# Rework of the per-head GLA schedule: small decay tiles repacked, sample queries copied out, and normalisation and gating reordered among the projection tiles

A Trainium2 kernel in Tile, reviewed for correctness before it was run.

## The reference

~~~python
import jax, jax.numpy as jnp
from jax import lax
import numpy as np
D_MODEL = 2048
BATCH = 1
SEQ = 512
DEPTH = 2
DEC_BATCH = 1
DEC_SEQ = 64
PAST_LEN = 128
CHUNK = 64
N_MIXERS = 2
N_GLA_LAYERS = (DEPTH + 1) // 2
N_CONV_LAYERS = DEPTH // 2
GLA_HEADS = 4
GLA_DK = D_MODEL // 2
GLA_DV = D_MODEL
GLA_DK_HEAD = GLA_DK // GLA_HEADS
GLA_DV_HEAD = GLA_DV // GLA_HEADS
GATE_RANK = 16
GATE_NORM = 16.0
GLA_IN = 2 * GLA_DK + 2 * GLA_DV + GATE_RANK
CONV_DIM = D_MODEL
CONV_WIDTH = 31
CONV_PAD = CONV_WIDTH - 1
CONV_IN = 3 * CONV_DIM
EPS = 1e-6
kernel_name = 'hybrid_gla_conformer_stream_step'
def _rmsnorm(x, g):
    x32 = x.astype(jnp.float32)
    y = x32 * lax.rsqrt(jnp.mean(x32 * x32, axis=-1, keepdims=True) + EPS)
    return (y * g.astype(jnp.float32)).astype(x.dtype)
def _layernorm(x, g, b):
    x32 = x.astype(jnp.float32)
    mu = jnp.mean(x32, axis=-1, keepdims=True)
    xc = x32 - mu
    y = xc * lax.rsqrt(jnp.mean(xc * xc, axis=-1, keepdims=True) + EPS)
    return (y * g.astype(jnp.float32) + b.astype(jnp.float32)).astype(x.dtype)
def _gla_recurrence(q, k, v, loga, s0):
    B, L, H, _ = q.shape
    dv = v.shape[-1]
    c = CHUNK if L >= CHUNK else L
    n = L // c
    def to_chunks(t):
        return t.reshape(B, n, c, H, t.shape[-1]).transpose(1, 0, 3, 2, 4)
    mask = jnp.tril(jnp.ones((c, c), dtype=bool))
    def step(S, inp):
        qc, kc, vc, ac = inp
        b = jnp.cumsum(ac, axis=-2)
        b_last = b[:, :, -1:, :]
        qe = qc * jnp.exp(b)
        ke = kc * jnp.exp(-b)
        att = jnp.where(mask, jnp.einsum('bhtd,bhsd->bhts', qe, ke), 0.0)
        o = jnp.einsum('bhts,bhsv->bhtv', att, vc) + jnp.einsum('bhtd,bhdv->bhtv', qe, S)
        kd = kc * jnp.exp(b_last - b)
        S = jnp.exp(b_last[:, :, 0, :])[..., None] * S + jnp.einsum('bhsd,bhsv->bhdv', kd, vc)
        return S, o
    S, o = lax.scan(step, s0, (to_chunks(q), to_chunks(k), to_chunks(v), to_chunks(loga)))
    o = o.transpose(1, 0, 3, 2, 4).reshape(B, L, H, dv)
    return o, S
def _gla_mixer(h, w_in, w_a2, b_a, g_norm, w_out, s0):
    B, L, _ = h.shape
    proj = h @ w_in
    q, k, v, r, a1 = jnp.split(
        proj, [GLA_DK, 2 * GLA_DK, 2 * GLA_DK + GLA_DV, 2 * GLA_DK + 2 * GLA_DV], axis=-1)
    loga = jax.nn.log_sigmoid((a1 @ w_a2 + b_a).astype(jnp.float32)) / GATE_NORM
    f32 = jnp.float32
    qh = q.astype(f32).reshape(B, L, GLA_HEADS, GLA_DK_HEAD) * (GLA_DK_HEAD ** -0.5)
    kh = k.astype(f32).reshape(B, L, GLA_HEADS, GLA_DK_HEAD)
    vh = v.astype(f32).reshape(B, L, GLA_HEADS, GLA_DV_HEAD)
    ah = loga.reshape(B, L, GLA_HEADS, GLA_DK_HEAD)
    o, s = _gla_recurrence(qh, kh, vh, ah, s0.astype(f32))
    o = o * lax.rsqrt(jnp.mean(o * o, axis=-1, keepdims=True) + EPS)
    o = o.reshape(B, L, GLA_DV) * g_norm.astype(f32)
    y = (o.astype(h.dtype) * jax.nn.silu(r)) @ w_out
    return y, s.astype(s0.dtype)
def _conv_mixer(h, w_in, b_in, conv_w, conv_b, ln_g, ln_b, w_out, buf):
    proj = h @ w_in + b_in
    a, ga, z = jnp.split(proj, [CONV_DIM, 2 * CONV_DIM], axis=-1)
    u = a * jax.nn.sigmoid(ga)
    u_ext = jnp.concatenate([buf.astype(u.dtype), u], axis=1)
    c = lax.conv_general_dilated(
        u_ext, conv_w[:, None, :], window_strides=(1,), padding='VALID',
        dimension_numbers=('NWC', 'WIO', 'NWC'), feature_group_count=CONV_DIM) + conv_b
    c = _layernorm(c, ln_g, ln_b)
    y = (jax.nn.silu(c) * jax.nn.silu(z)) @ w_out
    return y, u_ext[:, -CONV_PAD:, :]
def _trunk(x, gla_states, conv_bufs, norm_g, final_norm_g, gla_w_in, gla_w_a2, gla_b_a,
           gla_norm_g, gla_w_out, conv_w_in, conv_b_in, conv_w, conv_b, conv_ln_g,
           conv_ln_b, conv_w_out):
    new_gla, new_conv = [], []
    for i in range(DEPTH):
        h = _rmsnorm(x, norm_g[i])
        j = i // N_MIXERS
        if i % N_MIXERS == 0:
            y, s = _gla_mixer(h, gla_w_in[j], gla_w_a2[j], gla_b_a[j], gla_norm_g[j],
                              gla_w_out[j], gla_states[j])
            new_gla.append(s)
        else:
            y, s = _conv_mixer(h, conv_w_in[j], conv_b_in[j], conv_w[j], conv_b[j],
                               conv_ln_g[j], conv_ln_b[j], conv_w_out[j], conv_bufs[j])
            new_conv.append(s)
        x = x + y
    return _rmsnorm(x, final_norm_g), jnp.stack(new_gla), jnp.stack(new_conv)
def setup_inputs(seed: int = 0) -> dict:
    key = jax.random.key(seed)
    ks = jax.random.split(key, 20)
    n = jax.random.normal
    f = jnp.float32
    return {
        'x_prompt': n(ks[0], (BATCH, SEQ, D_MODEL), f),
        'x_sample': n(ks[1], (DEC_BATCH, DEC_SEQ, D_MODEL), f),
        'state_gla': 0.5 * n(ks[2], (N_GLA_LAYERS, DEC_BATCH, GLA_HEADS, GLA_DK_HEAD, GLA_DV_HEAD), f),
        'state_conv': 0.5 * n(ks[3], (N_CONV_LAYERS, DEC_BATCH, CONV_PAD, CONV_DIM), f),
        'norm_g': 1.0 + 0.02 * n(ks[4], (DEPTH, D_MODEL), f),
        'final_norm_g': 1.0 + 0.02 * n(ks[5], (D_MODEL,), f),
        'gla_w_in': n(ks[6], (N_GLA_LAYERS, D_MODEL, GLA_IN), f) * D_MODEL ** -0.5,
        'gla_w_a2': n(ks[7], (N_GLA_LAYERS, GATE_RANK, GLA_DK), f) * GATE_RANK ** -0.5,
        'gla_b_a': 0.1 * n(ks[8], (N_GLA_LAYERS, GLA_DK), f),
        'gla_norm_g': 1.0 + 0.02 * n(ks[9], (N_GLA_LAYERS, GLA_DV), f),
        'gla_w_out': n(ks[10], (N_GLA_LAYERS, GLA_DV, D_MODEL), f) * GLA_DV ** -0.5,
        'conv_w_in': n(ks[11], (N_CONV_LAYERS, D_MODEL, CONV_IN), f) * D_MODEL ** -0.5,
        'conv_b_in': 0.02 * n(ks[12], (N_CONV_LAYERS, CONV_IN), f),
        'conv_w': n(ks[13], (N_CONV_LAYERS, CONV_WIDTH, CONV_DIM), f) * CONV_WIDTH ** -0.5,
        'conv_b': 0.02 * n(ks[14], (N_CONV_LAYERS, CONV_DIM), f),
        'conv_ln_g': 1.0 + 0.02 * n(ks[15], (N_CONV_LAYERS, CONV_DIM), f),
        'conv_ln_b': 0.02 * n(ks[16], (N_CONV_LAYERS, CONV_DIM), f),
        'conv_w_out': n(ks[17], (N_CONV_LAYERS, CONV_DIM, D_MODEL), f) * CONV_DIM ** -0.5,
    }
def reference(x_prompt, x_sample, state_gla, state_conv, norm_g, final_norm_g, gla_w_in,
              gla_w_a2, gla_b_a, gla_norm_g, gla_w_out, conv_w_in, conv_b_in, conv_w, conv_b,
              conv_ln_g, conv_ln_b, conv_w_out):
    gla0 = jnp.zeros((N_GLA_LAYERS, x_prompt.shape[0], GLA_HEADS, GLA_DK_HEAD, GLA_DV_HEAD),
                     state_gla.dtype)
    conv0 = jnp.zeros((N_CONV_LAYERS, x_prompt.shape[0], CONV_PAD, CONV_DIM), state_conv.dtype)
    y_prompt, gla_p, conv_p = _trunk(
        x_prompt, gla0, conv0, norm_g, final_norm_g, gla_w_in, gla_w_a2, gla_b_a, gla_norm_g,
        gla_w_out, conv_w_in, conv_b_in, conv_w, conv_b, conv_ln_g, conv_ln_b, conv_w_out)
    y_sample, gla_s, conv_s = _trunk(
        x_sample, state_gla, state_conv, norm_g, final_norm_g, gla_w_in, gla_w_a2, gla_b_a,
        gla_norm_g, gla_w_out, conv_w_in, conv_b_in, conv_w, conv_b, conv_ln_g, conv_ln_b,
        conv_w_out)
    return (y_prompt, y_sample, gla_p, conv_p, gla_s, conv_s)
_drawn_inputs = setup_inputs
def setup_inputs(seed=0):
    import zlib
    import numpy as np
    out = dict(_drawn_inputs(seed))
    spreads = {}
    factors = {'final_norm_g': 2.74,
     'gla_norm_g': 5.071,
     'conv_b': 4.683,
     'conv_ln_g': 7.686,
     'conv_ln_b': 8.0}
    for name, (base, spread) in spreads.items():
        noise = np.random.default_rng([zlib.crc32(name.encode()), seed]).standard_normal(out[name].shape)
        drawn = base * np.exp(spread * noise) if base else spread * noise
        out[name] = __import__('jax').numpy.asarray(drawn.astype(out[name].dtype))
    for name, factor in factors.items():
        out[name] = (out[name] * factor).astype(out[name].dtype)
    return out
~~~

## The kernel before

This version passed the check below.

Parts that the change does not touch are left out, as marked.

~~~python
from contextlib import nullcontext
import numpy as np
import concourse.bacc as _bacc
import concourse.bass as bass
import concourse.mybir as mybir
from concourse.bass_utils import run_bass_kernel_spmd
from concourse.masks import make_identity
from concourse.tile import TileContext
F32 = mybir.dt.float32
F32R = mybir.dt.float32r
AF = mybir.ActivationFunctionType
ALU = mybir.AluOpType
PSUM = bass.MemoryType.PSUM
P = 128
D = 2048
KT = 16
TP = 512
TS = 64
T = TP + TS
HT = T // 2
H = 4
DKH = 256
DVH = 512
RANK = 16
EPS = 1e-6
PRIO = 400
WARM = 9
SQ_EARLY = 4
SIDE = 7
ZB = 8
Z_AFTER = (7,)
GN = 16.0
W = 31
PAD = 30
UX = PAD + TP + PAD + TS
CW = UX - PAD
S_OFF = PAD + TP + PAD
PC_G0, PC_G1, PC_GF, PC_BA, PC_GN = 0, 16, 32, 48, 56
PC_BIN, PC_CB, PC_LG, PC_LB, PC_CW = 72, 120, 136, 152, 168
PC_A = PC_CW
PC_ST = PC_CW + 16 * W
PC_N = PC_ST + 16 * PAD
def emit(nc, tc, x, wg, wa1, wa2, wgo, wc, wco, par, s0, y, sp_out, ss_out, cv_out):
# ... lines 44 to 55 left out
    def pool(name, bufs=1, **kw):
        cm = tc.tile_pool(name=name, bufs=bufs, **kw)
# ... lines 58 to 67 left out
    def psum_pool(key, name, bufs):
        psum[key] = tc.tile_pool(name=name, bufs=bufs, space=PSUM)
# ... lines 70 to 77 left out
    pr = cp.tile([P, PC_N], F32, name="pr")
    ident = cp.tile([P, P], F32, name="ident")
    onesr = cp.tile([P, P], F32R, name="onesr")
    ones = onesr.bitcast(F32)
    eps = cp.tile([P, 1], F32, name="eps")
# ... lines 83 to 85 left out
    def tmp(name, w=T, dt=F32):
        return s2.tile([P, w], dt, tag="s2", name=name)
# ... lines 88 to 92 left out
    def load_raw(src, half, name, p=None, tag="raw"):
        raw = (p or wraw).tile([P, 8, P], F32, tag=tag, name=name)
        state["dma"] = nc.sync.dma_start(raw, src[:, half * 8 : half * 8 + 8, :])
        return raw
    def to_unit(i, raw, w=8, src=None):
        hi = whl.tile([P, 8, P], F32R, tag="whi", name=f"whi{i}")
        lo = whl.tile([P, 8, P], F32R, tag="wlo", name=f"wlo{i}")
# ... lines 100 to 107 left out
    def plain_chunk(i, src, half):
# ... lines 109 to 111 left out
        raw = wraw.tile([P, 8, P], F32, tag="raw", name=f"raw{i}")
        hi = whl.tile([P, 8, P], F32R, tag="whi", name=f"whi{i}")
        lo = whl.tile([P, 8, P], F32R, tag="wlo", name=f"wlo{i}")
# ... lines 115 to 121 left out
    def plan_pair(w1, w2):
# ... lines 123 to 129 left out
        def u1(i):
            r1 = d["r1"]
            d["r2"] = r2 = load_raw(w2, 0, f"rawx{i}", wx["p"], "rawx")
            t2 = wx["p"].tile([P, 4, P], F32, tag="t2", name=f"t2_{i}")
# ... lines 134 to 175 left out
    def mm_k(ps, hi, lo, kk, k):
        st, sp = k == 0, k == KT - 1
        for j in range(2):
            nc.tensor.matmul(ps[j], hi[:, kk, :], ah[k][:, j * HT : (j + 1) * HT],
                             start=st, stop=False)
        for j in range(2):
            nc.tensor.matmul(ps[j], hi[:, kk, :], al[k][:, j * HT : (j + 1) * HT],
                             start=False, stop=False)
        for j in range(2):
            nc.tensor.matmul(ps[j], lo[:, kk, :], ah[k][:, j * HT : (j + 1) * HT],
                             start=False, stop=sp)
    def mm_chunk(ps, ci, half):
# ... lines 188 to 190 left out
    def new_slot(k, name):
        a = slot.tile([P, T], F32R, tag=f"ah{k}", name=f"{name}h{k}")
        b = slot.tile([P, T], F32R, tag=f"al{k}", name=f"{name}l{k}")
        return a, b
    LEAD = 4
    rot = {"n": 0}
    def bank(name):
        return psb.tile([P, 512], F32, tag="bank", name=name)[:, :HT]
    def main_tile(name):
        rot["n"] += 1
        if pool_s[0] is not None and rot["n"] % 3 == 0:
            return [pool_s[0].tile([P, 512], F32, tag="main", bufs=2, name=f"{name}_{j}")[:, :HT] for j in range(2)]
# ... lines 203 to 220 left out
    def make_ops(src1, src2, name, engs, plain=False):
        tags = {"A11": 0, "S2": 2, "S3": 4, "S1": 6}
        ops.clear()
        def put(n, h, src):
            t = []
            for part in "hl":
                if n in tags:
                    t.append(slot.tile([P, T], F32R, tag=f"a{part}{tags[n] + h}", name=f"{name}{n}{part}{h}"))
                else:
                    tag = "S4" if n == "A21" else n
                    t.append(wx[tag].tile([P, T], F32R, tag=f"{tag}{part}{h}", name=f"{name}{n}{part}{h}"))
# ... lines 232 to 254 left out
    def prod(dst, n, unit, o, start, stop):
        hi, lo = unit
        for k in range(4):
            a, b = (x[:, k % 2, :] for x in ops[n][k // 2])
            for i, (w, v) in enumerate(((hi, a), (hi, b), (lo, a))):
                nc.tensor.matmul(dst, w[:, o + k, :], v, start=start and k == 0 and i == 0,
                                 stop=stop and k == 3 and i == 2, skip_group_check=True)
    def plain8(dst, unit, start, stop, js=(0, 1)):
        hi, lo = unit
        for k in range(8):
            for i, (w, v) in enumerate(((hi, ah[8 + k]), (hi, al[8 + k]), (lo, ah[8 + k]))):
                for j in js:
                    nc.tensor.matmul(dst[j], w[:, k, :], v[:, j * HT : (j + 1) * HT],
                                     start=start[j] and k == 0 and i == 0, stop=stop[j] and k == 7 and i == 2,
                                     skip_group_check=True)
    def run_pair(c, f1, f2, addend, evac):
        c11, c21, c12 = (bank(f"c{n}_{f1}") for n in ("11", "21", "12"))
        pb = pool_s[0].tile([P, 512], F32, tag="main", bufs=2, name=f"cb_{f1}")[:, :HT]
# ... lines 273 to 308 left out
    def prod8(dst, n, unit, first):
        hi, lo = unit
        for k in range(8):
            a, b = operand(n, k)
            for i, (w, v) in enumerate(((hi, a), (hi, b), (lo, a))):
                nc.tensor.matmul(dst, w[:, k, :], v, start=first and k == 0 and i == 0,
                                 stop=k == 7 and i == 2, skip_group_check=True)
    def run_full(c, f1, f2, func, done, middle=None):
        c11, c12, c21 = (bank(f"d{n}_{f1}") for n in ("11", "12", "21"))
        pb = pool_s[0].tile([P, 512], F32, tag="main", bufs=2, name=f"db_{f1}")[:, :HT]
# ... lines 319 to 347 left out
    def run_plain(c, f1, f2, addend, evac):
# ... lines 349 to 351 left out
        for n in range(2):
            hi, lo = ready.pop(c + n)
            for k in range(8):
                for i, (w, p) in enumerate(((hi, 0), (hi, 1), (lo, 0))):
                    for j in range(2):
                        a = ops[f"A{j + 1}{k // 4 + 1}"][k % 4 // 2][p][:, k % 2, :]
                        nc.tensor.matmul(pst[n][j], w[:, k, :], a, start=k == 0 and i == 0, stop=False,
                                         skip_group_check=True)
            ensure(c + 5 + n)
# ... lines 361 to 364 left out
    def col_sums(dst, sqs, c0, c1):
# ... lines 366 to 371 left out
        for i, (w, sq) in enumerate(mms):
            nc.tensor.matmul(dst, w, sq[:, c0:c1], start=(i == 0), stop=(i == len(mms) - 1))
    def parts(src, name):
        hi, lo = tmp(f"{name}h", dt=F32R), tmp(f"{name}l", dt=F32R)
# ... lines 376 to 378 left out
    def rstd_from(sqs, n, name, c0=0, c1=T):
        w = c1 - c0
        v = tmp(f"v_{name}", w)
        yv = stat.tile([P, w], F32, tag="rs", name=f"rs_{name}", bufs=2)
        t = tmp(f"t_{name}", w)
        mt = pool_a[0].tile([P, 2, 512], F32, tag="acc", name=f"m_{name}") if pool_s[0] is None else None
        for j in range(w // HT):
            if mt is None:
                m = pool_s[0].tile([P, 512], F32, tag="ms", bufs=2, name=f"m_{name}{j}")
# ... lines 388 to 436 left out
    def last_u0(i, f):
        raw = load_raw(wco[f], 0, f"raw{i}")
        to_unit(i, raw)
        dt = (wraw if f == 15 else wx["p"]).tile([P, 8, P], F32R, tag="raw" if f == 15 else "rawx", name=f"d{f}")
# ... lines 441 to 448 left out
    def page(i, shape, name, dt=F32):
        return sp.tile(shape, dt, tag=i if isinstance(i, str) else f"pg{i}", name=name)
# ... lines 451 to 456 left out
    a1r = s2.tile([P, KT, RANK], F32, tag="s2", name="a1r")
# ... lines 458 to 474 left out
    warm = px.tile([P, 512], F32, tag="ms", bufs=2, name="warm")
    for _ in range(WARM):
        nc.tensor.matmul(warm[:, :P], ones, ones, start=True, stop=True)
    a1w = [page(6 + n, [P, 8, 96], f"a1w{n}", F32R) for n in range(2)]
    for half, aw in enumerate(a1w):
# ... lines 480 to 483 left out
    ssq = stat.tile([P, T], F32, tag="ssq", name="ssq0")
# ... lines 485 to 506 left out
    for half in range(2):
        for k in range(8 * half, 8 * half + 8):
            for a in (ah[k], al[k]):
                for j in range(2):
                    nc.tensor.matmul(psA[j][:96], a1w[half][:, k % 8, :], a[:, j * HT : (j + 1) * HT],
                                     start=(k == 0 and a is ah[k]), stop=(k == KT - 1 and a is al[k]))
        for b in range(2):
# ... lines 514 to 516 left out
    sqs = [ssq, tmp("ssq0b")]
    for k in range(KT):
        with tc.issue_after(split15) if k >= SQ_EARLY else nullcontext():
            add_sq(sqs[k // 8], xk(k)[:, 0, :], k % 8 == 0, f"x{k}", nc.gpsimd if k < 8 else nc.vector)
    nc.vector.tensor_tensor(ssq, ssq, sqs[1], ALU.add)
    a3f = s2.tile([96, T], F32, tag="s2", name="a3f")
    a3 = page(10, [96, T], "a3s", F32R)
    for j in range(2):
        nc.scalar.activation(a3f[:, j * HT : (j + 1) * HT], psA[j][:96], AF.Copy)
    q0r = []
    for b in range(2):
        t = tmp(f"q0r{b}")
        for j in range(2):
            nc.scalar.activation(t[:, j * HT : (j + 1) * HT], ps0[b][j], AF.Copy)
        q0r.append(t)
    wa2r = page(8, [96, 1024], "wa2r")
    with tc.issue_after(group1):
        nc.sync.dma_start(wa2r, wa2)
        nc.sync.dma_start(pr[:, PC_A:], par[:, PC_A:])
    w2 = page(9, [96, 1024], "w2s", F32R)
    nc.vector.tensor_copy(w2[:64], wa2r[:64])
    nc.vector.tensor_copy(w2[64:], wa2r[64:])
    nc.vector.tensor_tensor(w2[64:], wa2r[64:], w2[64:].bitcast(F32), ALU.subtract)
    nc.sync.dma_start(w2d, w2.bitcast(F32))
    rstd0 = rstd_from([parts(ssq, "ssx")], float(D), "x")
    nc.vector.tensor_tensor(a3f, a3f, rstd0[:96, :], ALU.mult)
    nc.scalar.activation(a3, a3f, AF.Copy)
    nc.vector.tensor_tensor(a3[32:64], a3f[32:64], a3[32:64].bitcast(F32), ALU.subtract)
    nc.sync.dma_start(a3d, a3.bitcast(F32))
    def evac_scaled(ps, dst):
        for j in range(2):
            js = slice(j * HT, (j + 1) * HT)
            nc.vector.tensor_tensor(dst[:, js], ps[j], rstd0[:, js], ALU.mult)
    def evac_copy(ps, dst, func=AF.Copy):
        for j in range(2):
            nc.scalar.activation(dst[:, j * HT : (j + 1) * HT], ps[j], func)
    for b in range(2):
        nc.vector.tensor_tensor(q0r[b], q0r[b], rstd0, ALU.mult)
        nc.sync.dma_start(pd[gla_first[0][b]], q0r[b])
    def to_pd(evac):
        def f(b, ps):
            t = tmp(f"p{b}")
            evac(ps, t)
            nc.sync.dma_start(pd[b], t)
        return f
    state["cap"] = base_o + 1
    run_groups(gla_first[1:2], to_pd(evac_scaled), 4)
    for k in range(KT):
        xn = xk(k)[:, 0, :]
        nc.vector.scalar_tensor_tensor(xn, xn, col(PC_G0, k), rstd0, ALU.mult, ALU.mult)
        if k < 8 and k % 2:
            nc.sync.dma_start(xnd[k // 2], xk(k - 1, 2)[:, :, HT:])
        split(k, xn, "n")
    xa = [(v[:, :, :HT], w[:, :, :HT], v[:, :, HT:], w[:, :, HT:])
          for v, w in ((xk(2 * h, 2), xk(8 + 2 * h, 2)) for h in range(4))]
    pages = ((6, 7, 11), (8, 9, 10), (0, 3, 1), (4, 2, 5))
    sums8.update((n, []) for n in ("S2", "S3", "S4"))
    for h in range(4):
        a11, a12, a21, a22 = xa[h]
        sub = nc.vector.tensor_tensor
        sub(a22, a21, a22, ALU.add)
        sub(a21, a11, a21, ALU.subtract)
        sub(a11, a22, a11, ALU.subtract)
        sub(a12, a12, a11, ALU.subtract)
        for n, i, src in zip(sums8, pages[h], (a11, a21, a12)):
            t = page(i, [P, 2, 2, HT], f"{n}_{h}", F32R)
            nc.scalar.activation(t[:, 0], src, AF.Copy)
            nc.vector.tensor_tensor(t[:, 1], src, t[:, 0].bitcast(F32), ALU.subtract)
            sums8[n].append(t)
    def second_half(k, src):
        h, l = ah[k][:, HT:], al[k][:, HT:]
        nc.scalar.activation(h, src, AF.Copy)
        nc.vector.tensor_tensor(l, src, h.bitcast(F32), ALU.subtract)
    run_groups(gla_first[2:], to_pd(evac_copy), 10)
    for k in range(8):
        second_half(k, xa[k // 2][3][:, k % 2, :])
    def restore():
        for h in range(4):
            t = tmp(f"a21_{h}").rearrange("p (k t) -> p k t", k=2)
            nc.sync.dma_start(t, xnd[h])
            for k in range(2):
                second_half(2 * h + k, t[:, k, :])
    def psum_split(hi, lo, ps):
        nc.scalar.activation(hi, ps, AF.Copy)
        nc.vector.tensor_tensor(lo, ps, hi.bitcast(F32), ALU.subtract)
    def to_tok(src, dst, sample, name):
        pt = px.tile([P, 512], F32, tag="ms", bufs=2, name=f"pt{name}")
        for i in range(4):
            nc.tensor.transpose(pt[:, i * P : (i + 1) * P], src[:, i * P : (i + 1) * P], ident)
        psum_split(dst[0], dst[1], pt.rearrange("p (i c) -> p i c", i=4))
        pt = px.tile([P, 512], F32, tag="ms", bufs=2, name=f"pu{name}")
        nc.tensor.transpose(pt[:TS, :P], src[:, TP:T], ident)
        psum_split(sample[0], sample[1], pt[:TS, :P])
    def to_dram(b, t):
        nc.sync.dma_start(pd[b], t)
    def v_done(b, t):
        h, vt = b // 12, b % 12 - 4
        vs = [s2.tile([P, 4, P], F32R, tag="s2", name=f"v{b}_{n}") for n in range(2)]
        us = sp.tile([P, 2, P], F32R, tag="vs", name=f"vs{b}", bufs=2)
        to_tok(t, vs, (us[:TS, 0], us[:TS, 1]), f"v{b}")
        for n, u in enumerate(vs):
            dst = vd[h, n][:, :, vt * P : (vt + 1) * P]
            nc.sync.dma_start(dst[:, :4, :], u.bitcast(F32))
            nc.sync.dma_start(dst[:TS, 4, :], us[:TS, n].bitcast(F32))
    for i, (b, n) in enumerate(gla_pairs):
        run_full(base_p + 7 * i, b, b + 1, AF.Silu if n == "r" else AF.Copy, v_done if n == "v" else to_dram,
                 restore if i == len(gla_pairs) - 1 else None)
    sums8.clear()
    pools.pop().__exit__(None, None, None)
    big = pool("big", 1)
    gp = pool("gp")
    def load(b):
        t = tmp(f"ld{b}")
        nc.sync.dma_start(t, pd[b])
        return t
    hd = {}
    def decay(h):
        d = hd[h]
        a3, w2 = (tmp(f"{n}_{h}", dt=F32R) for n in ("a3", "w2"))
        nc.gpsimd.dma_start(a3[:96, :], a3d)
        nc.gpsimd.dma_start(w2[:96, : 2 * P], w2d[:, 2 * h * P : 2 * (h + 1) * P])
        c2 = gp.tile([P, 2, T], F32, tag="qk", name=f"c2_{h}", bufs=3)
        eq = gp.tile([P, 2, T], F32, tag="qk", name=f"eq{h}", bufs=3)
        for dt in range(2):
            f = 2 * h + dt
            for j in range(2):
                pz = px.tile([P, 512], F32, tag="ms", bufs=2, name=f"pz{f}_{j}")
                nc.tensor.matmul(pz[:, :HT], w2[:96, dt * P : (dt + 1) * P], a3[:96, j * HT : (j + 1) * HT],
                                 start=True, stop=True)
                nc.vector.tensor_scalar(eq[:, dt, j * HT : (j + 1) * HT], pz[:, :HT], col(PC_BA, f), -1.0,
                                        ALU.add, ALU.mult)
        nc.scalar.activation(c2, eq, AF.Abs)
        nc.scalar.activation(c2, c2, AF.Exp, scale=-1.0)
        nc.scalar.activation(c2, c2, AF.Ln, bias=1.0)
        nc.vector.scalar_tensor_tensor(eq, eq, 0.0, c2, ALU.max, ALU.add)
        for dt in range(2):
            for i in range(5):
                n = P if i < 4 else TS
                ts = slice(i * P, i * P + n)
                nc.vector.tensor_tensor_scan(c2[:, dt, ts], ones[:, :n], eq[:, dt, ts], 0.0, ALU.mult, ALU.add)
        sm = gp.tile([P, 2, 16], F32, tag="sm", name=f"sm{h}", bufs=2)
        km = gp.tile([P, 2, 5], F32, tag="km", name=f"km{h}", bufs=2)
        ee = gp.tile([P, 2, 6], F32, tag="ee", name=f"ee{h}", bufs=2)
        r = sm[:, :, 0:4]
        tt = sm[:, :, 4:8]
        m = sm[:, :, 8:13]
        nc.vector.tensor_copy(r, c2[:, :, 63:TP:P])
        nc.vector.tensor_copy(tt, c2[:, :, 127:TP:P])
        for i in (2, 1, 0):
            nc.vector.tensor_tensor(tt[:, :, i : i + 1], tt[:, :, i : i + 1], tt[:, :, i + 1 : i + 2], ALU.add)
        nc.vector.tensor_tensor(m[:, :, 0:4], r, tt, ALU.subtract)
        nc.vector.tensor_scalar(m[:, :, 4:5], c2[:, :, T - 1 : T], -1.0, None, ALU.mult)
        nc.scalar.activation(km, m, AF.Exp, scale=1.0 / GN)
        o = 0
        for i in range(3):
            nc.vector.tensor_tensor(ee[:, :, o : o + 3 - i], m[:, :, i + 1 : 4],
                                    m[:, :, i : i + 1].broadcast_to([P, 2, 3 - i]), ALU.subtract)
            o += 3 - i
        nc.scalar.activation(ee, ee, AF.Exp, scale=-1.0 / GN)
        for dt in range(2):
            cv = c2[:, dt, :TP].rearrange("p (i t) -> p i t", i=4)
            nc.vector.tensor_tensor(cv, cv, r[:, dt, :].unsqueeze(2).broadcast_to([P, 4, P]), ALU.subtract)
        nc.scalar.activation(eq, c2, AF.Exp, scale=-1.0 / GN)
        nc.scalar.activation(c2, c2, AF.Exp, scale=1.0 / GN)
        d.update(eq=eq, ek=c2, km=km, ee=ee)
    def qk(h, name, dt):
        t = load(blk(h, name, dt))
        e = hd[h]["eq" if name == "q" else "ek"][:, dt, :]
        nc.vector.scalar_tensor_tensor(e, t, DKH ** -0.5 if name == "q" else 1.0, e, ALU.mult, ALU.mult)
    def causal(ap, n):
        nc.gpsimd.affine_select(out=ap, in_=ap, compare_op=ALU.is_ge, fill=0.0, base=0,
                                pattern=[[1, n]], channel_multiplier=-1)
    def products(a, b):
        return ((a[0], b[0]), (a[0], b[1]), (a[1], b[0]))
    OFFS = [0, 512, 896, 1152, 1280]
    def attention(h):
        d = hd[h]
        q, k = d["eq"], d["ek"]
        att = [gp.tile([P, 1344], F32R, tag=f"at{n}", name=f"at{n}{h}") for n in ("hi", "lo")]
        eo = 0
        first = None
        for i in range(5):
            n = TP - i * P if i < 4 else TS
            w = min(n, P)
            pa = px.tile([P, 512], F32, tag="ms", bufs=2, name=f"pa{h}_{i}")
            for dt in range(2):
                ins = nc.tensor.matmul(pa[:w, :w], k[:, dt, i * P : i * P + w], q[:, dt, i * P : i * P + w],
                                 start=(dt == 0), stop=(dt == 1)).ins
                first = first or ins
            if i < 3:
                for dt in range(2):
                    qs = tmp(f"qs{h}_{i}{dt}")
                    nc.vector.tensor_tensor(
                        qs[:, : n - P].rearrange("p (j t) -> p j t", t=P),
                        q[:, dt, (i + 1) * P : TP].rearrange("p (j t) -> p j t", t=P),
                        d["ee"][:, dt, eo : eo + 3 - i].unsqueeze(2).broadcast_to([P, 3 - i, P]), ALU.mult)
                    nc.tensor.matmul(pa[:, P:n], k[:, dt, i * P : (i + 1) * P], qs[:, : n - P],
                                     start=(dt == 0), stop=(dt == 1))
                eo += 3 - i
            o = OFFS[i]
            psum_split(att[0][:w, o : o + n], att[1][:w, o : o + n], pa[:w, :n])
            for t in att:
                causal(t[:w, o : o + w], w)
        d["att"] = att
        kd = [gp.tile([P, 5, DKH], F32R, tag=f"kd{n}", name=f"kd{n}{h}") for n in ("hi", "lo")]
        for dt in range(2):
            kt = tmp(f"kd{h}{dt}")
            for i in range(5):
                n = P if i < 4 else TS
                nc.scalar.activation(kt[:, i * P : i * P + n], k[:, dt, i * P : i * P + n], AF.Copy,
                                     scale=d["km"][:, dt, i : i + 1])
            js = slice(dt * P, (dt + 1) * P)
            to_tok(kt, [t[:, :4, js] for t in kd], [t[:TS, 4, js] for t in kd], f"kd{h}{dt}")
        d["kd"] = kd
        return first
    def output(h):
        d = hd[h]
        q, att, v = d["eq"], d["att"], d["v"]
        d["s0"] = s0t = gp.tile([P, 2, DVH], F32, tag="s0", name=f"s0_{h}")
        nc.sync.dma_start(s0t, s0[:, 2 * h : 2 * h + 2, :])
        ob = big.tile([P, 4, T], F32, tag="big", name=f"o{h}")
        sq = stat.tile([P, T], F32, tag="ssq", name=f"osq{h}")
        pairs = products(v, att)
        first = None
        for vt in range(4):
            vc = slice(vt * P, vt * P + P)
            po = px.tile([P, 512], F32, tag="ms", bufs=2, name=f"po{h}{vt}")
            for i in range(4):
                for n, (a, b) in enumerate(pairs):
                    ins = nc.tensor.matmul(po[:, i * P : TP], a[:, i, vc], b[:, OFFS[i] : OFFS[i] + TP - i * P],
                                           start=(i == 0 and n == 0), stop=(i == 3 and n == 2),
                                           skip_group_check=True).ins
                    first = first or ins
            nc.scalar.activation(ob[:, vt, :TP], po, AF.Copy)
            po = px.tile([P, 512], F32, tag="ms", bufs=2, name=f"pq{h}{vt}")
            for dt in range(2):
                nc.tensor.matmul(po[:, :TS], s0t[:, dt, vt * P : (vt + 1) * P], q[:, dt, TP:T],
                                 start=(dt == 0), stop=False)
            for n, (a, b) in enumerate(pairs):
                nc.tensor.matmul(po[:, :TS], a[:TS, 4, vc], b[:TS, 1280:1344], start=False, stop=(n == 2))
            nc.vector.tensor_copy(ob[:, vt, TP:T], po[:, :TS])
            add_sq(sq, ob[:, vt, :], vt == 0, f"o{h}{vt}")
        d.update(o=ob, sq=sq)
        return first
    def norm(h):
        ob, sq = hd[h]["o"], hd[h]["sq"]
        rs = rstd_from([parts(sq, f"sso{h}")], float(DVH), f"o{h}")
        for vt in range(4):
            nc.vector.scalar_tensor_tensor(ob[:, vt, :], ob[:, vt, :], col(PC_GN, 4 * h + vt), rs,
                                           ALU.mult, ALU.mult)
    def states(h):
        d = hd[h]
        km, v, s0t = d["km"], d["v"], d["s0"]
        pairs = products(d["kd"], v)
        for dt in range(2):
            dc = slice(dt * P, (dt + 1) * P)
            for sample in range(2):
                ps = px.tile([P, 512], F32, tag="ms", bufs=2, name=f"pS{h}{dt}{sample}")
                tiles = [(4, TS)] if sample else [(i, P) for i in range(4)]
                for m, (i, r) in enumerate(tiles):
                    for n, (a, b) in enumerate(pairs):
                        nc.tensor.matmul(ps, a[:r, i, dc], b[:r, i, :], start=(m == 0 and n == 0),
                                         stop=(m == len(tiles) - 1 and n == 2))
                if sample:
                    nc.vector.scalar_tensor_tensor(s0t[:, dt, :], s0t[:, dt, :], km[:, dt, 4:5], ps,
                                                   ALU.mult, ALU.add)
                    nc.sync.dma_start(ss_out[:, 2 * h + dt, :], s0t[:, dt, :])
                else:
                    so = tmp(f"so{h}{dt}")
                    nc.scalar.activation(so[:, :DVH], ps, AF.Copy)
                    nc.sync.dma_start(sp_out[:, 2 * h + dt, :], so[:, :DVH])
    def rblk(h, vt, ps=None):
        if ps is None:
            t = load(blk(h, "r", vt))
        else:
            t = tmp(f"r{h}{vt}")
            evac_copy(ps, t, AF.Silu)
        ob = hd[h]["o"]
        (nc.vector if h == 3 else nc.gpsimd).tensor_tensor(ob[:, vt, :], ob[:, vt, :], t, ALU.mult)
        if h < 3:
            nc.sync.dma_start(spill[4 * h + vt], ob[:, vt, :])
    def start_head(h):
        hd[h] = {}
        decay(h)
    def scores(h):
        for n in "qk":
            for dt in range(2):
                qk(h, n, dt)
        return attention(h)
    def values(h):
        hd[h]["v"] = v = [gp.tile([P, 5, DVH], F32R, tag=f"v{n}", name=f"v{n}{h}") for n in ("hi", "lo")]
        for n in range(2):
            nc.gpsimd.dma_start(v[n][:, :4, :], vd[h, n][:, :4, :])
            nc.gpsimd.dma_start(v[n][:TS, 4, :], vd[h, n][:TS, 4, :])
    def gates(h):
        for vt in range(4 if h < 3 else 1):
            rblk(h, vt)
    def heads_evac(b, ps):
        if b > blk(3, "r", 0):
            rblk(3, b - blk(3, "r", 0), ps)
            return
        for j in range(2):
            t = gp.tile([P, HT], F32, tag="ev", name=f"p{b}_{j}", bufs=2)
            nc.scalar.activation(t, ps[j], AF.Silu if b >= blk(2, "r", 0) else AF.Copy)
            nc.sync.dma_start(pd[b][:, j * HT : (j + 1) * HT], t)
    def tile(i, ins=None):
        with tc.issue_after(ins) if ins is not None else nullcontext():
            run_groups(gla_last[i : i + 1], heads_evac, base_l + 2 * i)
    start_head(0)
    tile(0)
    values(0)
    for h in range(H):
        pa = scores(h)
        if h:
            norm(h - 1)
            gates(h - 1)
        if h < 3:
            start_head(h + 1)
        if h == 0:
            tile(1)
        tile(2 * h + 2, pa)
        po = output(h)
        states(h)
        if h < 3:
            values(h + 1)
            tile(2 * h + 3, po)
    norm(3)
    gates(3)
    tile(9, po)
    pools.pop().__exit__(None, None, None)
    big3 = pool("big3", 1)
    def big_tile(g, name):
        if g == 0:
            return big.tile([P, 4, T], F32, tag="big", name=name)
        return big3.tile([P, 4, T], F32, tag=f"big{g}", name=name)
    def pair_pools():
        wx["p"] = pool("sxw")
        wx["A12"] = pool("sxa")
        wx["A22"] = wx["S4"] = pool("sxb")
        state["cap"] = 1 << 30
    def close_pair_pools(cap):
        state["cap"] = cap
        for _ in range(3):
            pools.pop().__exit__(None, None, None)
    pair_pools()
    ug = []
    for g in range(3):
        t = big_tile(g + 1, f"u{g}")
        for j in (0, 2):
            k = 4 * g + j
            nc.sync.dma_start(t[:, j : j + 2, :], spill[k : k + 2].rearrange("k p t -> p k t"))
        ug.append(t)
    sums = make_ops(lambda h: ug[0][:, 2 * h : 2 * h + 2, :], lambda h: ug[1][:, 2 * h : 2 * h + 2, :], "u",
                    (nc.vector, nc.vector), True)
    for k in range(8, 12):
        split(k, ug[2][:, k - 8, :], "u")
    for k in range(12, 16):
        split(k, hd[3]["o"][:, k - 12, :], "u")
    x1b = {0: big_tile(0, "x1_0")}
    ssq1 = stat.tile([P, T], F32, tag="ssq", name="ssq1")
    def go_addend(f):
        xr = tmp(f"xr{f}")
        nc.sync.dma_start(xr, x[:, f, :])
        return xr
    def go_evac(f, ps, xr):
        if f % 4 == 0 and f:
            x1b[f // 4] = big_tile(f // 4, f"x1_{f}")
        d = x1b[f // 4][:, f % 4, :]
        for j in range(2):
            js = slice(j * HT, (j + 1) * HT)
            nc.vector.tensor_tensor(d[:, js], ps[j], xr[:, js], ALU.add)
        nc.sync.dma_start(x1d[f], d)
        add_sq(ssq1, d, f == 0, f"x1{f}")
    run_plain(base_o, 0, 1, go_addend, go_evac)
    sums()
    for f in range(2, 16, 2):
        if f == 14:
            state["cap"] = base_c + 4
        run_pair(base_o + 3 * f - 2, f, f + 1, go_addend, go_evac)
    close_pair_pools(base_co + 1)
    lp = pool("lp")
    lz = pool("lz")
    for f in range(16):
        scaled_split(f, x1b[f // 4][:, f % 4, :], col(PC_G1, f), "h1")
    rstd1 = rstd_from([parts(ssq1, "ss1")], float(D), "x1")
    psum_close("e")
    pa_ = psum_pool("a", "psa", 2)
    pool_s[0] = None
    pool_a[0] = pa_
    cst = lp.tile([P, 16, 2 * PAD], F32, tag="cst", name="cst")
    cb = {}
    csum = stat.tile([P, T], F32, tag="ssq", name="csum")
    sg = {}
    zt = {}
    ux = {}
    ln = {}
    def evac1(ps, dst):
        with tc.high_priority(offset=PRIO):
            for j in range(2):
                js = slice(j * HT, (j + 1) * HT)
                ins = nc.vector.tensor_tensor(dst[:, js], ps[j], rstd1[:, js], ALU.mult).ins
        return ins
    def conv(f):
        half = CW // 2
        u = ux[f]
        acc = pa_.tile([P, 2, 512], F32, tag="acc", name=f"acc{f}")
        a = acc[:, :, :half]
        if f % 4 == 0:
            cb[f // 4] = big_tile(f // 4, f"c_{f}")
        c = cb[f // 4][:, f % 4, :]
        def v3(ap):
            return ap.rearrange("p (h t) -> p h t", h=2)
        def cw(w):
            return col(PC_CW, f * W + w)
        nc.scalar.activation(a, v3(u[:, :CW]), AF.Identity, bias=col(PC_CB, f), scale=cw(0))
        side = None
        for w in range(1, 1 + SIDE):
            t = lp.tile([P, CW], F32, tag="side" if w == 1 else "prod", name=f"sd{f}_{w}")
            nc.scalar.activation(t, u[:, w : w + CW], AF.Copy, scale=cw(w))
            if side is None:
                side = t
            else:
                nc.gpsimd.tensor_tensor(side, side, t, ALU.add)
        for w in range(1 + SIDE, W - 1):
            nc.vector.scalar_tensor_tensor(a, v3(u[:, w : w + CW]), cw(w), a, ALU.mult, ALU.add)
            if w == W - 6 and SIDE:
                nc.vector.tensor_tensor(a, a, v3(side), ALU.add)
        w = W - 1
        for lo, hi, o in ((0, half, 0), (half, TP, half), (S_OFF - PAD, CW, TP)):
            b, p0 = (0, lo) if hi <= half else (1, lo - half)
            nc.vector.scalar_tensor_tensor(c[:, o : o + hi - lo], u[:, w + lo : w + hi], cw(w),
                                           acc[:, b, p0 : p0 + hi - lo], ALU.mult, ALU.add)
        if f == 0:
            nc.gpsimd.tensor_copy(csum, c)
        else:
            nc.gpsimd.tensor_tensor(csum, csum, c, ALU.add)
    def conv_evac(b, ps):
        f = b % 16
        if b < 16:
            u = lp.tile([P, UX], F32, tag="ux", name=f"ux{f}", bufs=3)
            ux[f] = u
            nc.gpsimd.memset(u[:, :PAD], 0.0)
            nc.scalar.activation(u[:, PAD + TP : S_OFF], pr[:, PC_ST + f * PAD : PC_ST + (f + 1) * PAD], AF.Copy)
            g = sg.pop(f)
            with tc.high_priority(offset=PRIO):
                for j in range(2):
                    nc.vector.tensor_tensor(ps[j], ps[j], rstd1[:, j * HT : (j + 1) * HT], ALU.mult)
                for j, lo, hi, o in ((0, 0, HT, PAD), (1, HT, TP, PAD + HT), (1, TP, T, S_OFF)):
                    nc.vector.scalar_tensor_tensor(u[:, o : o + hi - lo], ps[j][:, lo - j * HT : hi - j * HT],
                                                   col(PC_BIN, f), g[:, lo:hi], ALU.add, ALU.mult)
            nc.scalar.activation(cst[:, f, :PAD], u[:, TP : TP + PAD], AF.Copy)
            nc.scalar.activation(cst[:, f, PAD:], u[:, UX - PAD :], AF.Copy)
            conv(f)
            if f == 15:
                centre(0, 2)
        elif b < 32:
            t = tmp(f"g{f}")
            evac1(ps, t)
            nc.scalar.activation(t, t, AF.Sigmoid, bias=col(PC_BIN, 16 + f))
            sg[f] = t
        else:
            t = lz.tile([P, T], F32, tag="z", name=f"z{f}", bufs=ZB)
            ins = evac1(ps, t)
            nc.scalar.activation(t, t, AF.Silu, bias=col(PC_BIN, 32 + f))
            zt[f] = t
            if b == cin[cin.index(15) + 3]:
                with tc.issue_after(ins):
                    centre(2, 16)
# ... lines 985 to 990 left out
    def centre(f0, f1):
        if f0 == 0:
            nc.sync.dma_start(cv_out, cst)
            ln["mean"] = mean = stat.tile([P, T], F32, tag="rs", name="mean", bufs=2)
            m = pa_.tile([P, 2, 512], F32, tag="acc", name="mean_ps")
# ... lines 996 to 1002 left out
    def layernorm():
        sq = [stat.tile([P, T], F32, tag="ssq", name="csq0"), tmp("csq1")]
# ... lines 1005 to 1023 left out
    ssq2 = stat.tile([P, T], F32, tag="ssq", name="ssq2")
# ... lines 1025 to 1078 left out
def build():
    nc = _bacc.Bacc("TRN2", target_bir_lowering=False, num_devices=1)
    def inp(name, shape):
        return nc.dram_tensor(name, shape, F32, kind="ExternalInput").ap()
    def out(name, shape):
        return nc.dram_tensor(name, shape, F32, kind="ExternalOutput").ap()
# ... lines 1085 to 1107 left out
def kernel(x_prompt, x_sample, state_gla, state_conv, norm_g, final_norm_g, gla_w_in, gla_w_a2, gla_b_a,
# ... lines 1109 to 1135 left out
    return (
        np.ascontiguousarray(yt[:TP]).reshape(1, TP, D),
        np.ascontiguousarray(yt[TP:]).reshape(1, TS, D),
        stt("sp"),
        np.ascontiguousarray(cv[:PAD]).reshape(1, 1, PAD, D),
# ... lines 1141 to 1144 left out
~~~

## The change

The change releases the large decay/query buffer of a head as soon as its attention scores are done, by copying the 64 sample columns of the scaled queries into a small tile `qs` that `output` reads. To pay for that tile, `sm` drops to one slot and `km` and `ee` share one tile `ke`. With the queries freed early, each head's norm and output gating move into its own iteration, next to `output(h)` and `states(h)`, instead of trailing into the next head.

~~~diff
--- before.py
+++ after.py
@@ -653,11 +653,11 @@
             for i in range(5):
                 n = P if i < 4 else TS
                 ts = slice(i * P, i * P + n)
                 nc.vector.tensor_tensor_scan(c2[:, dt, ts], ones[:, :n], eq[:, dt, ts], 0.0, ALU.mult, ALU.add)
-        sm = gp.tile([P, 2, 16], F32, tag="sm", name=f"sm{h}", bufs=2)
-        km = gp.tile([P, 2, 5], F32, tag="km", name=f"km{h}", bufs=2)
-        ee = gp.tile([P, 2, 6], F32, tag="ee", name=f"ee{h}", bufs=2)
+        sm = gp.tile([P, 2, 13], F32, tag="sm", name=f"sm{h}")
+        ke = gp.tile([P, 2, 11], F32, tag="ke", name=f"ke{h}", bufs=2)
+        km, ee = ke[:, :, :5], ke[:, :, 5:]
         r = sm[:, :, 0:4]
         tt = sm[:, :, 4:8]
         m = sm[:, :, 8:13]
         nc.vector.tensor_copy(r, c2[:, :, 63:TP:P])
@@ -716,8 +716,10 @@
             o = OFFS[i]
             psum_split(att[0][:w, o : o + n], att[1][:w, o : o + n], pa[:w, :n])
             for t in att:
                 causal(t[:w, o : o + w], w)
+        d["qs"] = gp.tile([P, 2, TS], F32, tag="qs", name=f"qsm{h}")
+        nc.vector.tensor_copy(d["qs"], q[:, :, TP:])
         d["att"] = att
         kd = [gp.tile([P, 5, DKH], F32R, tag=f"kd{n}", name=f"kd{n}{h}") for n in ("hi", "lo")]
         for dt in range(2):
             kt = tmp(f"kd{h}{dt}")
@@ -730,9 +732,9 @@
         d["kd"] = kd
         return first
     def output(h):
         d = hd[h]
-        q, att, v = d["eq"], d["att"], d["v"]
+        q, att, v = d["qs"], d["att"], d["v"]
         d["s0"] = s0t = gp.tile([P, 2, DVH], F32, tag="s0", name=f"s0_{h}")
         nc.sync.dma_start(s0t, s0[:, 2 * h : 2 * h + 2, :])
         ob = big.tile([P, 4, T], F32, tag="big", name=f"o{h}")
         sq = stat.tile([P, T], F32, tag="ssq", name=f"osq{h}")
@@ -749,9 +751,9 @@
                     first = first or ins
             nc.scalar.activation(ob[:, vt, :TP], po, AF.Copy)
             po = px.tile([P, 512], F32, tag="ms", bufs=2, name=f"pq{h}{vt}")
             for dt in range(2):
-                nc.tensor.matmul(po[:, :TS], s0t[:, dt, vt * P : (vt + 1) * P], q[:, dt, TP:T],
+                nc.tensor.matmul(po[:, :TS], s0t[:, dt, vt * P : (vt + 1) * P], q[:, dt, :],
                                  start=(dt == 0), stop=False)
             for n, (a, b) in enumerate(pairs):
                 nc.tensor.matmul(po[:, :TS], a[:TS, 4, vc], b[:TS, 1280:1344], start=False, stop=(n == 2))
             nc.vector.tensor_copy(ob[:, vt, TP:T], po[:, :TS])
@@ -826,23 +828,20 @@
     tile(0)
     values(0)
     for h in range(H):
         pa = scores(h)
-        if h:
-            norm(h - 1)
-            gates(h - 1)
         if h < 3:
             start_head(h + 1)
         if h == 0:
             tile(1)
         tile(2 * h + 2, pa)
         po = output(h)
+        norm(h)
         states(h)
+        gates(h)
         if h < 3:
             values(h + 1)
             tile(2 * h + 3, po)
-    norm(3)
-    gates(3)
     tile(9, po)
     pools.pop().__exit__(None, None, None)
     big3 = pool("big3", 1)
     def big_tile(g, name):
~~~

## The check

The check is the build for the chip, then a run in the instruction-level simulator with its race detector on. The run must end, and the outputs must be finite and agree with the reference within bounds. The ways it can end:

A. it passes
B. a data race: two accesses to the same memory (SBUF, PSUM or DRAM) that nothing orders, a PSUM bank conflict among them
C. a semaphore race: a wait that different increments can meet, or an increment or clear that is not ordered with a wait and can change what the wait sees
D. deadlock or hang: instructions wait on each other for ever, whether the build finds the cycle, the simulator stops, or the run times out
E. NaN or inf turns up in an output or on the way
F. wrong values: finite, but they differ from the reference by more than the check allows
G. a read of memory that was never written or still holds another tile's data, or an access out of bounds
H. the build refuses the kernel: no space, an operand or instruction that the hardware rules do not allow, or a check of the builder such as low-precision accumulation
I. the chip stops the program with an error

## The review, before the run

**DRAM hand-over of the gate blocks (least trusted).** `gates(h)` calls `rblk`, which loads `pd[blk(h, "r", vt)]` for four `vt` (one for head 3). Those rows must already have been written by `run_full` or by a `tile(i)` call through `heads_evac`. Tile derives dependencies from code order, so a load emitted before the store does not wait for it.

- Old order: `gates(0)`, `gates(1)`, `gates(2)` followed tiles 0..3, 0..5, 0..7.
- New order: `gates(h)` precedes `tile(2 * h + 3, po)`, so they follow tiles 0..2, 0..4, 0..6.
- `gates(3)` follows tile 8 in both.

The question is what tile 7 produces. The definition of `gla_last` is not shown, but the passing version constrains it:

- `base_l + 2 * i` gives two chunks per tile. `gla_first[0]` has two blocks and the next group starts at chunk 4, so tiles 0..8 hold one block each.
- `heads_evac` applies Silu from `blk(2, "r", 0)` upward and a plain copy below. `h, vt = b // 12, b % 12 - 4` gives 12 blocks per head. Head 3 q/k would wrongly receive Silu, head 0/1 r would wrongly receive Copy, and v needs `v_done`. The legal contents are q/k of heads 0..2 and r of heads 2 and 3.
- Head 3 r1..r3 need `hd[3]["o"]`, which exists only after `output(3)`, so they belong to tile 9.
- Tile 8 runs after the old `gates(2)`, so it can only hold head 3 r0, which `gates(3)` reads.
- Tile 7 runs after `scores(2)`, so it cannot hold q/k of heads 0..2. Only a head 2 r block remains.

The new `gates(2)` therefore loads a head 2 r row before tile 7 stores it. Tile sees a read followed by a write and at most makes the store wait. The row was never written, so the simulator returns its NaN fill. That fill would go through `tensor_tensor(ob[:, vt, :], ob[:, vt, :], t, ALU.mult)` into `spill`, then the output projection. Heads 0 and 1 are safe: their r blocks need Silu, so they come from `gla_pairs` before the head loop.

**SBUF space.** `qs` adds 512 B per partition. With 32 B padding, `sm` goes from 256 to 128 and `km`+`ee` from 256 to 192, a net +320 B. The byte-level trimming suggests a tight budget, and several pool sizes are hidden. A build refusal is a real second risk.

**`sm`, one slot.** All readers are inside `decay(h)`. The next head's first write waits for them. Safe.

**`ke`, two slots.** `km[4]` is read last in `states(h)`. The third use is `start_head(h+2)`, emitted after `states(h)`. Columns 0..4 and 5..10 are disjoint and fully written before use. Safe.

**`qs`, one slot.** It is written in `attention(h)` and read by the sample matmul in `output(h)`. Head h+1 writes it later. Shapes agree: `[P, 2, 64]` from `q[:, :, TP:]`. The float32 values are copied unchanged. Safe.

**`qk`, three slots.** The last reader of `eq` is now in `attention`, which only shortens its life. Safe.

**`ob`, `ssq` and `rs`.** `big` has one slot. `norm(h)` and `gates(h)` finish with it before `output(h+1)` in code order, and the spill DMA is tracked. Safe.

**PSUM and deadlock.** `norm(h)` takes `ms` banks between `output` and `states`. Its inputs come only from earlier work, so no slot cycle appears. `tile(9, po)` still follows `norm(3)`.

**Numerics.** The arithmetic is unchanged apart from the early gate row.

A 4%, B 3%, C 1%, D 4%, E 30%, F 4%, G 42%, H 11%, I 1%.

Forecast: G

## The result

The version produced NaN or inf.

~~~text
NonfiniteError: pd_59 has 73728 nan elements, 100%
~~~

## The repair

A later version passed the same check. Against the failing version:

~~~diff
--- before.py
+++ after.py
@@ -831,22 +831,22 @@
         pa = scores(h)
         if h < 3:
             start_head(h + 1)
         if h == 0:
             tile(1)
         tile(2 * h + 2, pa)
         po = output(h)
         norm(h)
         states(h)
+        if h < 3:
+            tile(2 * h + 3, po)
+            values(h + 1)
         gates(h)
-        if h < 3:
-            values(h + 1)
-            tile(2 * h + 3, po)
     tile(9, po)
     pools.pop().__exit__(None, None, None)
     big3 = pool("big3", 1)
     def big_tile(g, name):
         if g == 0:
             return big.tile([P, 4, T], F32, tag="big", name=name)
         return big3.tile([P, 4, T], F32, tag=f"big{g}", name=name)
     def pair_pools():
         wx["p"] = pool("sxw")
~~~

## Why

**The fault.** The change moved `gates(h)` from the next trip into its own trip, ahead of the last projection tile of that trip:

`gates(h)`
`if h < 3:`
`values(h + 1)`
`tile(2 * h + 3, po)`

`gates` calls `rblk`, and for `vt` in `range(4 if h < 3 else 1)` that runs `t = load(blk(h, "r", vt))`, a DMA out of `pd`. Rows of `pd` are filled in part by `tile(i)`, through `nc.sync.dma_start(pd[b][:, j * HT : (j + 1) * HT], t)` in `heads_evac`.

Tiles called before each gating, counted from the loop:

| | before the change | failing | repair |
|---|---|---|---|
| `gates(0)` | 0..3 | 0..2 | 0..3 |
| `gates(1)` | 0..5 | 0..4 | 0..5 |
| `gates(2)` | 0..7 | 0..6 | 0..7 |
| `gates(3)` | 0..8 | 0..8 | 0..8 |

If one of tiles 3, 5 and 7 produces an r block of the head just gated, the load stands in the code ahead of the store. Tile takes its dependencies from code order, so it sees a read followed by a later write. At most the store waits for the load, and nothing makes the load wait for the data.

**How the message comes about.** 73728 is 128 × 576, that is P × T: one whole block of `pd`. At 100%, neither half had been stored. The simulator fills unwritten memory with NaN, and the error names `pd_59`, the DRAM side, so the values were already NaN in the source of the load. In the head loop only `qk` and `rblk` load from `pd`. The change does not alter the order of `scores(h)` against the tiles, so only the loads in `rblk` moved across a store.

**Which trip.** `gla_last` is among the lines left out, so this part is inferred. `heads_evac` uses `AF.Silu if b >= blk(2, "r", 0) else AF.Copy`. An r block of head 0 or 1 sent that way would lack its Silu, and the earlier version passed. That leaves `gates(2)` ahead of `tile(7)`.

**The repair.** The cure is that `tile(2 * h + 3, po)` now stands before `gates(h)`. Store precedes load in code order, so Tile orders the load after the store, and the tile counts are again those of the version that passed. This restores the true dependency rather than silencing a check.

The repair also puts `values(h + 1)` after the tile. `values` loads from `vd`, not `pd`, and in both earlier versions it came before the tile, so it has no part in this fault. A repair that moves only `gates(h)` below the `if` block should suffice (not run).

**Not involved.** The `qs` copy, the `ke` tile with its `km` and `ee` views, the one-slot `sm` and the new place of `norm(h)` all remain in the passing version.

**Not settled.** The evidence does not show which block the name `pd_59` stands for. The numbering in `b // 12` gives 48 blocks, 0 to 47, so 59 is probably not a block index.

## On a chip

Yes, by the code: the load is issued with no dependency on the later store, so the gate block would be whatever that DRAM held before, and the part of the head's output that it gates would be multiplied by it. A chip need not hold NaN there, so the result could be finite and silently wrong. This rests on the order in the code; no chip run is shown.

## The review in hindsight

The review named the cause and chose another letter. The deciding step was right: it listed which tiles come before each `gates(h)` in the old and new order. It then used the Silu threshold in `heads_evac`, the need for `hd[3]["o"]` and the fact that the earlier version passed to place a head 2 r block in tile 7.

The slip came in turning the cause into a symptom. It wrote "the simulator returns its NaN fill" and then "Forecast: G", with 42% for G against 30% for E. The read of the never-written `pd` block was not reported here as a read of unwritten memory; it was reported as NaN. The message speaks of nan elements and of no earlier owner of the `pd` block. By the review's own sentence, the first thing to be reported would be a non-finite value.

It also followed the fill into the multiply with `ob`, while the message names `pd` itself, one step earlier.

Its second worry, SBUF space, did not come true: the repaired version keeps the same small tiles and builds.

## What to carry to other kernels

When a consumer is moved earlier in a Tile kernel, list for each trip which producers were emitted before it in the old order and in the new one, including those that hand data over through DRAM. Tile derives its waits from code order, so a load written ahead of its store is treated as a read followed by a write and raises no race. In this run such a read of never-written memory showed up as NaN in the whole block, and an element count equal to one block's size points at the missing store.
